# A change to a kernel

A Trainium2 kernel in raw Bass. Each change is traced through the code before it is run; then its result is given, and at the end why.

## The inputs

From the reference program:

~~~python
D_MODEL = 1024
BATCH = 1
SEQ = 1024
DEPTH = 1
CTX_LEN = 256
GRID_W = 64
NORM_EPS = 1e-6
ROPE_BASE = 10000.0
Q_BLOCK = 128
GDN_HEADS = 4
GDN_DK = 128
GDN_DV = 128
GDN_CHUNK = 64
CONV_W = 5
GDN_WIDTH = GDN_HEADS * GDN_DV
GDN_QK = GDN_HEADS * GDN_DK
GDN_CONV_CH = 2 * GDN_QK + GDN_WIDTH
GDN_COLS = GDN_CONV_CH + GDN_WIDTH + 4 * GDN_HEADS
MLA_HEADS = 4
MLA_Q_RANK = 256
MLA_KV_RANK = 128
MLA_NOPE = 64
MLA_ROPE = 32
MLA_V = 64
MLA_WIDTH = MLA_HEADS * MLA_V
MLA_COLS = MLA_Q_RANK + MLA_KV_RANK + MLA_ROPE + MLA_WIDTH
MLA_SCALE = (MLA_NOPE + MLA_ROPE) ** -0.5
DIFF_HEADS = 4
DIFF_QK = 32
DIFF_V = 64
DIFF_WIDTH = DIFF_HEADS * DIFF_V
DIFF_QK_COLS = DIFF_HEADS * 2 * DIFF_QK
DIFF_COLS = 2 * DIFF_QK_COLS + 2 * DIFF_WIDTH
DIFF_SCALE = DIFF_QK ** -0.5
MIX_WIDTH = GDN_WIDTH + MLA_WIDTH + DIFF_WIDTH
IN_COLS = GDN_COLS + MLA_COLS + DIFF_COLS
kernel_name = 'hybrid_parallel_groups_dit_block'
_drawn_inputs = setup_inputs
def setup_inputs(seed: int = 0) -> dict:
    key = jax.random.key(seed)
    ks = jax.random.split(key, 20)
    L = DEPTH
    def nrm(k, shape, s):
        return jax.random.normal(k, shape, jnp.float32) * s
    dt = jnp.exp(jax.random.uniform(ks[11], (L, 2, GDN_HEADS), jnp.float32,
                                    minval=math.log(1e-3), maxval=math.log(1e-1)))
    return {
        'x': nrm(ks[0], (BATCH, SEQ, D_MODEL), 1.0),
        'c': nrm(ks[1], (BATCH, D_MODEL), 1.0),
        'ctx': nrm(ks[2], (BATCH, CTX_LEN, D_MODEL), 1.0),
        'c_ctx': nrm(ks[3], (D_MODEL,), 1.0),
        'ada_w': nrm(ks[4], (L, D_MODEL, 3 * D_MODEL), 0.5 * D_MODEL ** -0.5),
        'ada_b': nrm(ks[5], (L, 3 * D_MODEL), 0.01),
        'pre_gain': 1.0 + nrm(ks[6], (L, D_MODEL), 0.02),
        'post_gain': 1.0 + nrm(ks[7], (L, D_MODEL), 0.02),
        'w_in': nrm(ks[8], (L, D_MODEL, IN_COLS), D_MODEL ** -0.5),
        'gdn_conv': nrm(ks[9], (L, CONV_W, GDN_CONV_CH), CONV_W ** -0.5),
        'gdn_a_log': jnp.log(jax.random.uniform(ks[10], (L, 2, GDN_HEADS), jnp.float32, minval=1.0, maxval=16.0)),
        'gdn_dt_bias': dt + jnp.log(-jnp.expm1(-dt)),
        'gdn_out_gain': 1.0 + nrm(ks[12], (L, GDN_DV), 0.02),
        'mla_q_gain': 1.0 + nrm(ks[13], (L, MLA_Q_RANK), 0.02),
        'mla_w_uq': nrm(ks[14], (L, MLA_Q_RANK, MLA_HEADS * (MLA_NOPE + MLA_ROPE)), MLA_Q_RANK ** -0.5),
        'mla_kv_gain': 1.0 + nrm(ks[15], (L, MLA_KV_RANK), 0.02),
        'mla_w_ukv': nrm(ks[16], (L, MLA_KV_RANK, MLA_HEADS * (MLA_NOPE + MLA_V)), MLA_KV_RANK ** -0.5),
        'diff_lambda': nrm(ks[17], (L, 4, DIFF_QK), 0.1),
        'diff_sub_gain': 1.0 + nrm(ks[18], (L, DIFF_V), 0.02),
        'w_out': nrm(ks[19], (L, MIX_WIDTH, D_MODEL), MIX_WIDTH ** -0.5),
    }
def setup_inputs(seed=0):
    import zlib
    import numpy as np
    out = dict(_drawn_inputs(seed))
    spreads = {}
    factors = {'ada_b': 4.635,
     'pre_gain': 6.936,
     'post_gain': 8.0,
     'gdn_out_gain': 8.0,
     'mla_q_gain': 8.0,
     'mla_w_uq': 3.785,
     'mla_kv_gain': 8.0,
     'diff_lambda': 8.0,
     'diff_sub_gain': 8.0}
    for name, (base, spread) in spreads.items():
        noise = np.random.default_rng([zlib.crc32(name.encode()), seed]).standard_normal(out[name].shape)
        drawn = base * np.exp(spread * noise) if base else spread * noise
        out[name] = __import__('jax').numpy.asarray(drawn.astype(out[name].dtype))
    for name, factor in factors.items():
        out[name] = (out[name] * factor).astype(out[name].dtype)
    return out
~~~

## The kernel

This version passes the check below. Parts that the changes do not touch are left out, as marked.

~~~python
import math
from contextlib import ExitStack
import numpy as np
import concourse.bass as bass
from concourse import mybir
F32 = mybir.dt.float32
ALU = mybir.AluOpType
ACT = mybir.ActivationFunctionType
AX = mybir.AxisListType
P = 128
D = 1024
KD = D // P
LAT, CTX = 1024, 256
TOK = LAT + CTX
NT = TOK // P
NLAT = LAT // P
SEG = 512
H = 4
# ... lines 19 to 32 left out
GDN_TILES = ["misc"] + ["k"] * H + ["q"] * H + ["v"] * H
# ... lines 34 to 51 left out
def hybrid_block(nc, x, ctx_in, cols_d, const_d, rope_d, ada_w, w_in, w_uq, w_ukv, w_out, out):
    es = ExitStack()
    with es:
# ... lines 55 to 58 left out
        def need(eng, s, n):
            if n > 0:
                eng.wait_ge(s, n)
        ps = es.enter_context(nc.psum_tensor("ps", [P, 8, SEG], F32))
# ... lines 63 to 68 left out
        arena = sb("arena", [P, ARENA_KB * 256])
        def view(kb, *shape):
            n = int(np.prod(shape))
            lo = int(kb * 256)
            assert lo + n <= ARENA_KB * 256
            v = arena[:, lo:lo + n]
            if len(shape) == 2:
                v = v.rearrange("p (a b) -> p a b", b=shape[1])
            if len(shape) == 3:
                v = v.rearrange("p (a b c) -> p a b c", b=shape[1], c=shape[2])
            return v
        def col(name, i=0, n=1):
            return cols[:, COLS[name][0] + i:COLS[name][0] + i + n]
        def cst(name):
            return const[:, CONSTS.index(name), :]
        def heads(ap):
            return ap.unsqueeze(1).broadcast_to([P, H, P])
        def per_head(ap):
            return ap.unsqueeze(2).broadcast_to([P, H, P])
        ident, ones = cst("ident"), cst("ones")
        small = sb("small", [P, 16 + 16 + 48 + 16 + 8 + 2 * NT + 6])
# ... lines 90 to 98 left out
        ssq = take(NT)
        rstd = take(NT)
# ... lines 101 to 112 left out
        kT = view(40, H, TOK)
        qT = view(60, H, LAT)
        k_tok = view(76, NT, H * P)
        v_tok = view(96, NT, H * P)
# ... lines 117 to 127 left out
        gates = sb("gates", [P, 16 * NT + 13 * 8 * NT])
        lg = gates[:, 0:16 * NT].rearrange("p (c n) -> p c n", n=16)
        def gate(i):
            lo = 16 * NT + i * 8 * NT
            return gates[:, lo:lo + 8 * NT].rearrange("p (c n) -> p c n", n=8)
        xa, na, en, sp, g_, beta, gam, tot, dtk, EG, EKD, GL, bek = [gate(i) for i in range(13)]
# ... lines 134 to 146 stand in the diff
        Vn = view(32, 2, H * P)
        Vs = view(36, 2, H * P)
        t2 = view(164, 2, H * P)
        Um = view(168, 2, H * P)
        o_acc = view(148, NLAT, H * P)
        o_sq = view(0, NLAT * H, P)
# ... lines 153 to 159 left out
        dv_tok = view(108, NT, H * DIFF_V)
# ... lines 161 to 169 left out
        V_tok = view(148, NT, H * MLA_V)
# ... lines 171 to 191 left out
        wo_sb = [view(164 + 4 * k, D) if k < 5 else view(72 + 4 * (k - 5), D) for k in range(KD)]
        y_buf = view(118, 2, D)
        x_buf = view(126, 2, D)
        y_junk = view(134, D)
        yst = sb("yst", [P, 2 * NLAT])
        names = """cols_in const_in rope_in uq_in x_in0 x_in1 x_in2 x_in3 ada_in0 ada_in1 ada_in2 w_in0 w_in1 w_in2
# ... lines 198 to 204 stand in the diff
        n_sq n_mm n_ln n_exp n_done mq_mm mq_ev mq_swap mq_t mq_c mq_done mk_mm mk_ev mk_rope mv_mm mv_ev kr_mm kr_t kr_c kr_done
        qz_done sc_mm mx_done p_exp l_inv w_done wt_mm wt_ev_a wt_ev_d pv_mm pv_ev d_sqd d_red d_ln d_exp d_norm ot_mm mix_b
        wo_in y_mm y_sq y_ln y_exp y_scaled x2_in0 x2_in1 y_out0 y_out1 y_added""".split()
        sm = {n: sem(n) for n in names}
        x_in = [sm[f"x_in{i}"] for i in range(4)]
        ada_in = [sm[f"ada_in{i}"] for i in range(3)]
# ... lines 211 to 216 left out
        NG = len(GDN_TILES)
# ... lines 218 to 220 left out
        def aux_jobs():
            jobs = []
            for i in range(NG + 3):
                if 0 <= i - 2 < NG and GDN_TILES[i - 2] in "qk":
                    for s, w in segments(ntok(GDN_TILES[i - 2])):
                        jobs.append(("ones", i - 2, s, w, i))
# ... lines 227 to 229 left out
                if 0 <= t < NG and GDN_TILES[t] == "misc":
                    jobs.append(("logits", t, 0, TOK, i))
                if 0 <= t < NG and GDN_TILES[t] in "kv":
# ... lines 233 to 235 left out
        AUX = aux_jobs()
        def aux_at(i, what):
            return [(j, a) for j, a in enumerate(AUX) if a[4] == i and a[0] in what]
        def head_of(t):
            return (t - 1) % H
        def y_of(t):
            kind = GDN_TILES[t]
            return {"q": lambda: qT[:, head_of(t), :], "k": lambda: kT[:, head_of(t), :],
                    "v": lambda: yv[t % 2]}[kind]()
        QKI = [t for t in range(NG) if GDN_TILES[t] in "qk"]
# ... lines 246 to 256 left out
        ROPED = [j for j, k in enumerate(REST_TILES) if k in ("dq", "dk")]
        ZT = [j for j, k in enumerate(REST_TILES) if k[0] == "z" or k == "dz"]
        CT = [j for j, k in enumerate(REST_TILES) if j not in ZT]
# ... lines 260 to 269 left out
        def _(sp):
# ... lines 271 to 285 left out
            for i in range(W_RING, NG):
                sp.wait_ge(sm["in_mm"], i - W_RING + 1)
# ... lines 288 to 290 left out
            sp.dma_start(hT_spill, arena[:, 0:KD * TOK]).then_inc(sm["spill"], 16)
            sp.wait_ge(sm["evac_done"], 1)
            sp.dma_start(kr_spill, misc[KR0:KR0 + MLA_ROPE, :]).then_inc(sm["spill_kr"], 16)
            for i in range(NG, NG + W_RING):
                sp.wait_ge(sm["in_mm"], min(i - W_RING + 1, NG))
                sp.dma_start(w_ring[:, i % W_RING, :, :], w_in[i]).then_inc(w_in_s[i % W_RING], 16)
            sp.wait_ge(sm["spill"], 16)
            sp.wait_ge(sm["spill_kr"], 16)
# ... lines 299 to 307 left out
            for i in range(NG + W_RING, len(TILES)):
                sp.wait_ge(sm["in2_mm"], i - W_RING + 1 - NG)
# ... lines 310 to 345 left out
        def project(pe, i, n, free_sem, free_n, done, parity=None):
            parity = i % 2 if parity is None else parity
            pe.wait_ge(w_in_s[i % W_RING], 16 * (i // W_RING + 1))
            if free_sem is not None:
                need(pe, free_sem, free_n)
# ... lines 351 to 366 left out
        def _(pe):
            mm, tr = nc.tensor.matmul, nc.tensor.transpose
# ... lines 369 to 378 left out
            def turn_mod(piece):
# ... lines 380 to 382 left out
                need(pe, sm["mod_add"], piece)
                for j in range(KD):
                    last = tr(ps[:, 2, 2 * j:2 * j + 2], mod_row[0:2, j * P:(j + 1) * P], ident[0:2, 0:2])
# ... lines 386 to 396 left out
            for i in range(2):
                last = mm(ps[:, i, :], ones, gp_diag[:, 4 * i:4 * i + 4, :], start=True, stop=True)
            last.then_inc(sm["gp_mm"], 1)
            for i in range(NG + 3):
                if i < NG:
# ... lines 402 to 405 left out
                    project(pe, i, ntok(GDN_TILES[i]), sm["evac_done"], i - 1, sm["in_mm"])
                for j, (_, t, s, w, _) in aux_at(i, ("ones",)):
                    if s == 0:
                        pe.wait_ge(sm["sq_done"], QKI.index(t) + 1)
                    wait_aux(pe, j)
                    mm(ps[:, 6 + j % 2, 0:w], ones, sqb[t % 2][:, s:s + w], start=True,
                       stop=True).then_inc(sm["aux_mm"], 1)
                for j, (what, t, s, w, _) in aux_at(i, ("gates", "turn", "logits")):
                    wait_aux(pe, j)
                    bank = 6 + j % 2
                    if what == "gates":
                        pe.wait_ge(sm["gt_d"], 4)
                        g8 = ps[:, bank, 0:8 * NT].rearrange("p (c n) -> p c n", n=8)
                        mm(g8[:, :, 0:4], cst("triu"), g_[:, :, 0:4], start=True, stop=True)
                        mm(g8[:, :, 4:8], cst("tril"), g_[:, :, 4:8], start=True, stop=True)
                        last = mm(ps[:, bank, 128:128 + 8 * NT].rearrange("p (c n) -> p c n", n=8), ones, g_,
                                  start=True, stop=True)
                    elif what == "logits":
                        for c in range(NT):
                            last = tr(ps[:, bank, 16 * c:16 * c + 16], misc[0:16, c * P:(c + 1) * P],
                                      ident[0:16, 0:16])
                    else:
                        if s == 0 and GDN_TILES[t] == "k":
                            pe.wait_ge(sm["fin_done"], QKI.index(t) + 1)
                        if s == 0:
                            pe.wait_ge(sm["silu_done"], t)
                        src = y_of(t)
# ... lines 433 to 485 stand in the diff
                    m = 2 * i + d
                    c = order[d][i]
                    cc = slice(c * P, (c + 1) * P)
                    if i == 0:
                        pe.wait_ge(sm["s_init"], 2)
                    need(pe, sm["s_upd"], m - 1)
                    lat_before = len([q for q in LATSTEP if q <= m - 2])
                    need(pe, sm["o1_done"], lat_before)
                    for h in range(H):
                        last = mm(ps[:, 4 * d, h * P:(h + 1) * P], kT[:, h, cc], S[:, d, h * P:(h + 1) * P],
                                  start=True, stop=True)
                    last.then_inc(sm["ks_mm"], 1)
                    if c < NLAT:
                        need(pe, sm["t2_done"], lat_before)
                        for h in range(H):
                            last = mm(ps[:, 4 * d + 3, h * P:(h + 1) * P], qT[:, h, cc], S[:, d, h * P:(h + 1) * P],
                                      start=True, stop=True)
                        last.then_inc(sm["qs_mm"], 1)
                for d in range(2):
# ... lines 505 to 507 left out
                    for h in range(H):
                        last = mm(ps[:, 4 * d + 1, h * P:(h + 1) * P], Um[:, d, h * P:(h + 1) * P],
                                  R[:, d, h * P:(h + 1) * P], start=True, stop=True)
                    last.then_inc(sm["tr4_mm"], 1)
                for d in range(2):
# ... lines 513 to 515 left out
                    for h in range(H):
                        last = mm(ps[:, 4 * d + 2, h * P:(h + 1) * P], k_tok[:, c, h * P:(h + 1) * P],
                                  Vs[:, d, h * P:(h + 1) * P], start=True, stop=True)
                    last.then_inc(sm["ds_mm"], 1)
                    if c < NLAT:
                        for h in range(H):
                            last = mm(ps[:, 4 * d, h * P:(h + 1) * P], QK[:, d * NLAT + c, h * P:(h + 1) * P],
# ... lines 523 to 525 left out
            for j in range(NR + 1):
                if j < NR:
# ... lines 528 to 535 left out
                    project(pe, NG + j, ntok(REST_TILES[j]), None, 0, sm["in2_mm"], parity=j % 2)
                for a, (kind, t, s, w, jj) in enumerate(AUX2):
                    if jj != j:
                        continue
                    need(pe, sm["aux2_read"], a - 1)
                    bank = 6 + a % 2
                    if kind == "za":
                        pe.wait_ge(sm["o_ready"], 1)
                        h = t - first_of["za"]
                        for c in range(w // P):
                            cc = s // P + c
# ... lines 547 to 595 left out
            for h in range(H):
                if h == 0:
                    pe.wait_ge(sm["mv_ev"], NT // 2)
# ... lines 599 to 694 left out
        def _(act):
# ... lines 696 to 728 left out
            A(GP[:, :], ps[:, 0:2, :], ACT.Copy).then_inc(sm["GP_done"], 1)
            def turned_out(i):
                for j, (what, t, s, w, _) in aux_at(i, ("turn", "logits")):
                    act.wait_ge(sm["aux_mm"], j + 1)
                    bank = 6 + j % 2
                    if what == "logits":
                        A(gates[:, 0:16 * NT], ps[:, bank, 0:16 * NT], ACT.Copy).then_inc(sm["aux_read"], 1)
# ... lines 736 to 738 left out
                    A(dst[:, s // P:(s + w) // P, h * P:(h + 1) * P],
                      ps[:, bank, 0:w].rearrange("p (c n) -> p c n", n=P), ACT.Copy,
                      scale=0.5 if GDN_TILES[t] == "v" else 1.0).then_inc(sm["aux_read"], 1)
            def gates_a(part):
                if part == 0:
                    act.wait_ge(sm["gt_d"], 2)
# ... lines 745 to 749 left out
                else:
                    act.wait_ge(sm["gt_d"], 7)
# ... lines 752 to 754 left out
            for i in range(NG + 3):
# ... lines 756 to 759 left out
                if i < NG:
                    act.wait_ge(sm["in_mm"], i + 1)
                    b = 3 * (i % 2)
                    if i == 0:
                        A(misc[:, 0:LAT], ps[:, b:b + 2, :], ACT.Copy)
                        A(misc[:, LAT:TOK], ps[:, b + 2, 0:CTX], ACT.Copy).then_inc(sm["evac_done"], 1)
                    else:
                        if i < 3:
                            act.wait_ge(sm["pad_done"], 6)
                        need(act, sm["conv_step"], 5 * (i - 2))
                        op = A(raw[i % 2][:, 2:2 + LAT], ps[:, b:b + 2, :], ACT.Copy)
                        if GDN_TILES[i] != "q":
                            op = A(raw[i % 2][:, CTX_RAW:CTX_RAW + CTX], ps[:, b + 2, 0:CTX], ACT.Copy)
                        op.then_inc(sm["evac_done"], 1)
                t = i - 1
                if 1 <= t < NG:
                    n = LAT if GDN_TILES[t] == "q" else CV_W
                    act.wait_ge(sm["conv_step"], 5 * t)
                    need(act, sm["silu_done"], t - 1)
                    A(ebuf[:, 0:n], cv[t % 2][:, 0:n], ACT.Tanh, scale=0.5).then_inc(sm["exp_done"], 1)
                jobs = aux_at(i, ("ones",))
                for j, (_, t, s, w, _) in jobs:
                    act.wait_ge(sm["aux_mm"], j + 1)
                    big = float(DK) if GDN_TILES[t] == "q" else 1.0
                    A(sqb[t % 2][:, s:s + w], ps[:, 6 + j % 2, 0:w], ACT.Ln, scale=big,
                      bias=eps_q if GDN_TILES[t] == "q" else eps_k).then_inc(sm["aux_read"], 1)
                if jobs:
                    j, (_, t, _, _, _) = jobs[-1]
                    n = ntok(GDN_TILES[t])
# ... lines 789 to 803 stand in the diff
                act.wait_ge(sm["qs_mm"], LATSTEP.index(m) + 1)
                need(act, sm["oa_done"], len([q for q in LATSTEP if q <= m - 2]))
                for h in range(H):
                    op = A(t2[:, d, h * P:(h + 1) * P], ps[:, 4 * d + 3, h * P:(h + 1) * P], ACT.Copy,
                           scale=EG[:, c, 4 * d + h:4 * d + h + 1])
# ... lines 809 to 814 left out
            for j, kind in enumerate(REST_TILES):
# ... lines 816 to 818 left out
                if j in ZT:
                    z = ZT.index(j)
                    need(act, sm["z_done"], z - 1)
                    A(zexp[:, z % 2, :], ps[:, b:b + 2, :], ACT.Tanh, scale=0.5).then_inc(sm["z_exp"], 1)
                    continue
                if kind == "dv":
                    need(act, sm["aux2_mm"], len([a for a in AUX2 if a[4] <= j]) if i else 0)
                dst = {"cq": lambda: cq[:, i, :], "ckv": lambda: ckv, "dq": lambda: dq[:, i, :],
                       "dk": lambda: dk[:, i, :], "dv": lambda: dvT}[kind]()
                op = A(dst[:, 0:LAT], ps[:, b:b + 2, :], ACT.Copy, scale=DIFF_SCALE if kind == "dq" else 1.0)
                if kind not in LAT_ONLY:
                    op = A(dst[:, LAT:TOK], ps[:, b + 2, 0:CTX], ACT.Copy)
# ... lines 831 to 841 left out
            for h in range(H):
                act.wait_ge(sm["mq_mm"], h + 1)
                b = 2 * (h % 2)
                A(QTm[0:MLA_QK, h, :], ps[0:MLA_QK, b:b + 2, :], ACT.Copy, scale=MLA_SCALE).then_inc(sm["mq_ev"], 1)
            for v in range(NT // 2):
                act.wait_ge(sm["mv_mm"], v + 1)
                A(V_tok[:, 2 * v:2 * v + 2, :], ps[:, v % 2, :].rearrange("p (a b) -> p a b", a=2),
                  ACT.Copy).then_inc(sm["mv_ev"], 1)
            for h in range(H):
                act.wait_ge(sm["mk_mm"], h + 1)
                b = 3 * (h % 2)
                A(KTm[0:MLA_NOPE, h, 0:LAT], ps[0:MLA_NOPE, b:b + 2, :], ACT.Copy)
                A(KTm[0:MLA_NOPE, h, LAT:TOK], ps[0:MLA_NOPE, b + 2, 0:CTX], ACT.Copy).then_inc(sm["mk_ev"], 1)
                if h == 0:
                    act.wait_ge(sm["kr_done"], 1)
                A(KTm[KR0:MLA_QK, h, :], krT[KR0:MLA_QK, :], ACT.Copy).then_inc(sm["mk_rope"], 1)
# ... lines 858 to 867 left out
            def turned(n, gi):
# ... lines 869 to 872 left out
                A(wT[:, n % 2, s:s + w], ps[:, 6, 0:w], ACT.Copy).then_inc(sm["wt_ev_a"], 1)
# ... lines 874 to 902 left out
        def _(dve):
# ... lines 904 to 954 left out
            V.tensor_tensor(gp_diag, ident.unsqueeze(1).broadcast_to([P, KD, P]),
                            gp_col.unsqueeze(2).broadcast_to([P, KD, P]), ALU.mult).then_inc(sm["diag_done"], 1)
            def gates_d0():
                logits_read = [j for j, a in enumerate(AUX) if a[0] == "logits"][0] + 1
                dve.wait_ge(sm["aux_read"], logits_read)
                V.tensor_tensor(xa, lg[:, :, 8:16], col("dt", 0, 8).unsqueeze(1).broadcast_to([P, NT, 8]),
                                ALU.add).then_inc(sm["gt_d"], 1)
                dve.wait_ge(sm["gt_d"], 1)
                V.scalar_tensor_tensor(out=na, in0=xa, scalar=-1.0, in1=xa, op0=ALU.mult,
                                       op1=ALU.max).then_inc(sm["gt_d"], 1)
                dve.wait_ge(sm["gt_a"], 4)
                V.scalar_tensor_tensor(out=sp, in0=xa, scalar=0.0, in1=en, op0=ALU.max,
                                       op1=ALU.add).then_inc(sm["gt_d"], 1)
                dve.wait_ge(sm["gt_d"], 3)
                V.scalar_tensor_tensor(out=g_, in0=sp, scalar=-1.0, in1=ea[:, :].unsqueeze(1).broadcast_to([P, NT, 8]),
                                       op0=ALU.mult, op1=ALU.mult).then_inc(sm["gt_d"], 1)
            def gates_d1():
                gj = [j for j, a in enumerate(AUX) if a[0] == "gates"][0]
                gb = 6 + gj % 2
                dve.wait_ge(sm["aux_mm"], gj + 1)
                V.tensor_copy(gam, ps[:, gb, 0:8 * NT].rearrange("p (c n) -> p c n", n=8)).then_inc(sm["gt_d"], 1)
                V.tensor_copy(tot, ps[:, gb, 128:128 + 8 * NT].rearrange("p (c n) -> p c n", n=8)).then_inc(sm["gt_d"], 1)
                dve.wait_ge(sm["gt_d"], 6)
                V.tensor_scalar(beta, beta, 1.0, None, ALU.add).then_inc(sm["aux_read"], 1)
                V.tensor_tensor(dtk, tot, gam, ALU.subtract).then_inc(sm["gt_d"], 1)
                dve.wait_ge(sm["aux_read"], gj + 1)
                dve.wait_ge(sm["gt_d"], 7)
                V.reciprocal(beta, beta).then_inc(sm["gt_d"], 1)
                dve.wait_ge(sm["gt_d"], 8)
                dve.wait_ge(sm["gt_a"], 7)
                V.tensor_tensor(bek, beta, EKD, ALU.mult).then_inc(sm["gt_d"], 1)
            for i in range(NG + 1):
# ... lines 987 to 990 left out
                if 1 <= i < NG:
                    n = LAT if GDN_TILES[i] == "q" else CV_W
                    dve.wait_ge(sm["evac_done"], i + 1)
                    need(dve, sm["silu_done"], i - 2)
# ... lines 995 to 1005 left out
                if 1 <= t < NG:
# ... lines 1007 to 1009 left out
                    if GDN_TILES[t] == "v" and t >= 2 and GDN_TILES[t - 2] == "v":
                        dve.wait_ge(sm["aux_mm"], max(j for j, a in enumerate(AUX) if a[1] == t - 2) + 1)
                    op = V.scalar_tensor_tensor(out=y[:, 0:LAT], in0=ebuf[:, 0:LAT], scalar=1.0,
                                                in1=cv[t % 2][:, 0:LAT], op0=ALU.add, op1=ALU.mult)
                    if GDN_TILES[t] != "q":
# ... lines 1015 to 1055 stand in the diff
            dve.wait_ge(sm["gt_d"], 9)
            for i in range(NT):
                for d in range(2):
                    m = 2 * i + d
                    c = order[d][i]
                    dve.wait_ge(sm["ks_mm"], m + 1)
# ... lines 1062 to 1064 left out
                    V.tensor_tensor(R[:, d, :], v_tok[:, c, :], R[:, d, :], ALU.subtract).then_inc(sm["r_done"], 1)
                for d in range(2):
# ... lines 1067 to 1071 left out
                    need(dve, sm["qkv_mm"], len([q for q in LATSTEP if q <= m - 2]))
# ... lines 1073 to 1086 left out
            V.tensor_reduce(o_stat[:, 0:NLAT * H], o_sq, AX.X, ALU.add).then_inc(sm["ostat_d"], 1)
            dve.wait_ge(sm["ostat_a"], 2)
            oa3 = o_acc.rearrange("p c (h n) -> p (c h) n", n=P)
            V.tensor_tensor(oa3, oa3, o_stat[:, NLAT * H:].unsqueeze(2).broadcast_to([P, NLAT * H, P]),
# ... lines 1091 to 1095 left out
            V.tensor_reduce(lamt[:, 0:2], lp, AX.X, ALU.add).then_inc(sm["lam_d"], 1)
# ... lines 1097 to 1104 left out
            for j in range(len(REST_TILES) + 1):
                if j < len(REST_TILES) and j in ZT:
# ... lines 1107 to 1109 left out
                    need(dve, sm["aux2_read"], len([e for e in AUX2 if e[0] == "za" and e[1] <= j - 2]))
# ... lines 1111 to 1162 left out
            V.tensor_tensor(lamt[:, 5:6], lamt[:, 1:2], lamt[:, 0:1], ALU.subtract).then_inc(sm["lam_d"], 1)
# ... lines 1164 to 1166 left out
            def row_max(n):
                for st in sets_of(n):
                    dve.wait_ge(sm["sc_mm"], st + 1)
                    b = 3 * (st % 2)
                    V.tensor_reduce(nmax[:, st:st + 1], ps[:, b:b + 3, :].rearrange("p a b -> p (a b)")[:, 0:TOK],
                                    AX.X, ALU.max, negate=True).then_inc(sm["mx_done"], 1)
# ... lines 1173 to 1206 left out
            def square(qb):
# ... lines 1208 to 1210 left out
                V.tensor_reduce(dss[:, 4 * qb:4 * qb + 4], d_sq, AX.X, ALU.add).then_inc(sm["d_red"], 1)
# ... lines 1212 to 1255 left out
        def _(pool):
            G = nc.gpsimd
            pool.wait_ge(sm["ada_mm"], 3)
            for r in raw:
                G.memset(r[:, 0:2], 0.0).then_inc(sm["pad_done"], 1)
                G.memset(r[:, LAT + 2:LAT + 6], 0.0).then_inc(sm["pad_done"], 1)
                G.memset(r[:, RAW_W - 2:RAW_W], 0.0).then_inc(sm["pad_done"], 1)
            for i in range(NG + 3):
                t = i - 1
                if 1 <= t < NG:
                    y = y_of(t)
                    if GDN_TILES[t] in "qk":
                        n = ntok(GDN_TILES[t])
                        pool.wait_ge(sm["silu_done"], t)
                        need(pool, sm["fin_done"], QKI.index(t) - 1)
                        G.tensor_tensor(sqb[t % 2][:, 0:n], y[:, 0:n], y[:, 0:n], ALU.mult).then_inc(sm["sq_done"], 1)
                t = i - 2
                if t in QKI:
                    n = ntok(GDN_TILES[t])
# ... lines 1275 to 1295 stand in the diff
                                    ).then_inc(sm["pool_w"], 1)
                    G.tensor_tensor(b["At"], b["E"][:, 4:8, :], per_head(beta[:, c, 4:8]), ALU.mult
# ... lines 1298 to 1323 stand in the diff
            G.memset(view(148, 16 * 256), 0.0).then_inc(sm["s_init"], 1)
            pool.wait_ge(sm["s_init"], 2)
            def h3(ap):
                return ap.rearrange("p (h n) -> p h n", n=P)
            for i in range(NT + 1):
                for d in range(2):
                    m = 2 * i + d
                    if i < NT:
                        c = order[d][i]
                        need(pool, sm["tr4_mm"], m - 1)
                        G.tensor_tensor(h3(Um[:, d, :]), h3(Q_all[:, c, :]), heads(cst("triu" if d == 0 else "tril")),
                                        ALU.mult).then_inc(sm["um_done"], 1)
                        need(pool, sm["s_upd"], m - 1)
                        G.tensor_tensor(h3(Sg[:, d, :]), h3(S[:, d, :]), per_head(GL[:, c, 4 * d:4 * d + 4]),
                                        ALU.mult).then_inc(sm["sg_done"], 1)
                    if m - 2 in LATSTEP:
# ... lines 1340 to 1342 left out
                        need(pool, sm["oa_done"], li)
                        G.tensor_tensor(o_acc[:, c, :], o_acc[:, c, :], t2[:, d, :], ALU.add
# ... lines 1345 to 1348 left out
            G.tensor_tensor(o_sq, oa, oa, ALU.mult).then_inc(sm["osq_done"], 1)
            for j, kind in enumerate(REST_TILES + [""]):
                if j - 1 in ROPED:
# ... lines 1352 to 1354 left out
                    a = max(q for q, e in enumerate(AUX2) if e[1] == t)
# ... lines 1356 to 1358 left out
                    G.tensor_tensor(dst, dst, rope[:, 0, :], ALU.mult).then_inc(sm["rope_done"], 1)
                    pool.wait_ge(sm["rope_done"], 2 * r + 1)
                    pool.wait_ge(sm["aux2_read"], a + 1)
                    G.tensor_tensor(dst, dst, rbuf, ALU.add).then_inc(sm["rope_done"], 1)
# ... lines 1363 to 1365 left out
            for k in range(2):
                G.tensor_tensor(cq_sq[:, k, :], cq[:, k, :], cq[:, k, :], ALU.mult).then_inc(sm["n_sq"], 1)
            G.tensor_tensor(kv_sq, ckv, ckv, ALU.mult).then_inc(sm["n_sq"], 1)
            for qb in range(NLAT):
# ... lines 1370 to 1375 left out
                for i in range(2):
                    G.tensor_tensor(dqz[qb % 2][:, 4 * i:4 * i + 4, :],
                                    dq[:, i, qb * P:(qb + 1) * P].unsqueeze(1).broadcast_to([P, 4, P]),
                                    col("quad", 0, 4).unsqueeze(2).broadcast_to([P, 4, P]),
# ... lines 1380 to 1450 left out
~~~

## The check

Each version is built for the chip and then run in the instruction-level simulator with its race detector on. The run must end, and the outputs must be finite and agree with the reference within bounds. A version can fail by a data race, a semaphore race, a deadlock, NaN or inf, wrong values, a read of memory that it has not written, or a refusal by the build. The simulator fills memory that was never written with NaN and refuses most reads of bytes that still belong to an earlier tile.

## Change 1, to the kernel above

~~~diff
--- before.py
+++ after.py
@@ -134,13 +134,13 @@
         ea = sb("ea", [P, 8])
         Q_all = view(0, NT, H * P)
         QK = view(116, 2 * NLAT, H * P)
-        wk = [20, 30]
-        def inv_buf(s):
-            b = wk[s]
-            c = 164 + 4 * s
-            return {"gbc": view(b, 8, P), "M": view(b, H, P), "N": view(b + 2, H, P), "E": view(b + 4, 8, P),
-                    "At": view(b + 8, H, P), "P": view(c, H, P), "X": view(c + 2, H, P), "tmp": view(c + 2, H, P)}
-        iv = [inv_buf(0), inv_buf(1)]
+        INVERSES = [[0, 1, 2, 3], [4, 5, 6, 7], [8, 9]]
+        def inv_buf(b):
+            return {"gbc": view(b, 8, P), "M": view(b, H, P), "N": view(b + 2, H, P), "tmp": view(b, H, P),
+                    "At": view(b + 4, H, P), "E": view(b + 6, 8, P), "P": view(b + 6, H, P), "X": view(b + 8, H, P)}
+        iv = [inv_buf(b) for b in (20, 30, 148, 158)]
+        def inv_index(g, lev, s):
+            return 6 * sum(len(q) for q in INVERSES[:g]) + lev * len(INVERSES[g]) + s
         S = view(20, 2, H * P)
         Sg = view(24, 2, H * P)
         R = view(28, 2, H * P)
@@ -198,7 +198,7 @@
         setup c_exp c_one c_rec c_silu ada_mm row_read mod_turn mod_add mod_A gp_done ssq_done rs_done xn_done xT_mm hT_dve hT_act
         diag_done gp_mm GP_done in_mm evac_done conv_step exp_done silu_done sq_done aux_mm aux_read rn_done
         fin_done pad_done misc_out spill spill_kr gt_d gt_a
-        gbc_done pre_mm ex_done e_done pool_w at_done qk_done pool_q tr_mm p_done mn_done x_mm xs_done pq_mm upd
+        gbc_done gb_mm pre_mm ex_done e_done pool_w at_done qk_done q_step tr_mm p_done mn_done x_mm xs_done pq_mm upd
         s_init um_done sg_done ks_mm qs_mm r_done tr4_mm vv_done ds_mm qkv_mm s_upd t2_done o1_done oa_done
         osq_done ostat_d ostat_a o_ready hT_back kr_back in2_mm z_exp z_done c_evac aux2_mm aux2_read
         raw_cos rope_t rope_done lam_d lam_a
@@ -433,53 +433,55 @@
                         for c in range(w // P):
                             last = tr(ps[:, bank, c * P:(c + 1) * P], src[:, s + c * P:s + (c + 1) * P], ident)
                     last.then_inc(sm["aux_mm"], 1)
-            for pair in range(NT // 2):
-                for s in range(2):
-                    c = 2 * pair + s
-                    b = 4 * s
+            for g, group in enumerate(INVERSES):
+                for s, c in enumerate(group):
                     pe.wait_ge(sm["gbc_done"], c + 1)
-                    if pair == 0:
-                        need(pe, sm["aux_read"], len(AUX))
-                    need(pe, sm["upd"], 2 * (((pair - 1) * 6 + 5) * 2 + s + 1))
+                    if g == 0:
+                        pe.wait_ge(sm["aux_read"], len(AUX))
+                        pe.wait_ge(sm["evac_done"], NG)
+                    for d in range(2):
+                        for h in range(H):
+                            last = mm(ps[:, 2 * s + d, h * P:(h + 1) * P], iv[s]["gbc"][:, 4 * d + h, :],
+                                      cst("triu") if d == 0 else cst("tril"), start=True, stop=True)
+                    last.then_inc(sm["gb_mm"], 1)
+                for s, c in enumerate(group):
                     cc = slice(c * P, (c + 1) * P)
+                    pe.wait_ge(sm["ex_done"], 8 * (c + 1))
                     for h in range(H):
-                        mm(ps[:, b, h * P:(h + 1) * P], kT[:, h, cc], kT[:, h, cc], start=True, stop=True)
+                        last = mm(ps[:, 2 * s, h * P:(h + 1) * P], kT[:, h, cc], kT[:, h, cc], start=True, stop=True)
                     if c < NLAT:
                         for h in range(H):
-                            mm(ps[:, b + 1, h * P:(h + 1) * P], kT[:, h, cc], qT[:, h, cc], start=True, stop=True)
-                    for d in range(2):
-                        for h in range(H):
-                            last = mm(ps[:, b + 2 + d, h * P:(h + 1) * P], iv[s]["gbc"][:, 4 * d + h, :],
-                                      cst("triu") if d == 0 else cst("tril"), start=True, stop=True)
+                            last = mm(ps[:, 2 * s + 1, h * P:(h + 1) * P], kT[:, h, cc], qT[:, h, cc],
+                                      start=True, stop=True)
                     last.then_inc(sm["pre_mm"], 1)
-                for s in range(2):
-                    c = 2 * pair + s
-                    pe.wait_ge(sm["pool_q"], 2 * (c + 1))
+                for s, c in enumerate(group):
+                    pe.wait_ge(sm["q_step"], 2 * (c + 1))
                     for h in range(H):
-                        last = tr(ps[:, 4 * s, h * P:(h + 1) * P], Q_all[:, c, h * P:(h + 1) * P], ident)
+                        last = tr(ps[:, 2 * s, h * P:(h + 1) * P], Q_all[:, c, h * P:(h + 1) * P], ident)
                     last.then_inc(sm["tr_mm"], 1)
                 for lev in range(6):
-                    for s in range(2):
-                        c = 2 * pair + s
-                        n = (pair * 6 + lev) * 2 + s
+                    for s, c in enumerate(group):
+                        n = inv_index(g, lev, s)
+                        pe.wait_ge(sm["mn_done"], 2 * n + 1)
+                        for h in range(H):
+                            last = mm(ps[:, 2 * s, h * P:(h + 1) * P], iv[s]["At"][:, h, :], iv[s]["M"][:, h, :],
+                                      start=True, stop=True)
+                        last.then_inc(sm["x_mm"], 1)
+                    for s, c in enumerate(group):
+                        n = inv_index(g, lev, s)
+                        pe.wait_ge(sm["xs_done"], n + 1)
                         pe.wait_ge(sm["mn_done"], 2 * n + 2)
+                        if lev < 5:
+                            for h in range(H):
+                                last = mm(ps[:, 2 * s, h * P:(h + 1) * P], iv[s]["N"][:, h, :], iv[s]["X"][:, h, :],
+                                          start=True, stop=True)
+                            last.then_inc(sm["pq_mm"], 1)
                         if lev == 0:
                             pe.wait_ge(sm["qk_done"], 2 * min(c + 1, NLAT))
                         for h in range(H):
-                            last = mm(ps[:, 4 * s + 1, h * P:(h + 1) * P], iv[s]["At"][:, h, :], iv[s]["M"][:, h, :],
+                            last = mm(ps[:, 2 * s + 1, h * P:(h + 1) * P], iv[s]["X"][:, h, :], iv[s]["N"][:, h, :],
                                       start=True, stop=True)
-                        last.then_inc(sm["x_mm"], 1)
-                    for s in range(2):
-                        n = (pair * 6 + lev) * 2 + s
-                        pe.wait_ge(sm["xs_done"], n + 1)
-                        if lev < 5:
-                            for h in range(H):
-                                mm(ps[:, 4 * s + 2, h * P:(h + 1) * P], iv[s]["N"][:, h, :], iv[s]["X"][:, h, :],
-                                   start=True, stop=True)
-                        for h in range(H):
-                            last = mm(ps[:, 4 * s + 3, h * P:(h + 1) * P], iv[s]["X"][:, h, :], iv[s]["N"][:, h, :],
-                                      start=True, stop=True)
-                        last.then_inc(sm["pq_mm"], 1)
+                        last.then_inc(sm["pq_mm"], 1 if lev < 5 else 2)
             pe.wait_ge(sm["upd"], 2 * 60)
             for i in range(NT):
                 for d in range(2):
@@ -789,15 +791,26 @@
                     act.wait_ge(sm["aux_read"], j + 1)
                     A(sqb[t % 2][:, 0:n], sqb[t % 2][:, 0:n], ACT.Exp, scale=-0.5).then_inc(sm["rn_done"], 1)
                 turned_out(i)
-            for pair in range(NT // 2):
-                for s in range(2):
-                    c = 2 * pair + s
+            for g, group in enumerate(INVERSES):
+                for s, c in enumerate(group):
+                    if g == 0:
+                        act.wait_ge(sm["gt_d"], 9)
+                        act.wait_ge(sm["in_mm"], NG)
+                        act.wait_ge(sm["aux_mm"], len(AUX))
+                        act.wait_ge(sm["fin_done"], len(QKI))
+                        act.wait_ge(sm["spill"], 16)
+                        act.wait_ge(sm["spill_kr"], 16)
+                    else:
+                        act.wait_ge(sm["upd"], 2 * (inv_index(g - 1, 5, s) + 1))
+                    A(iv[s]["gbc"], g_[:, c, :].unsqueeze(2).broadcast_to([P, 8, P]), ACT.Copy
+                      ).then_inc(sm["gbc_done"], 1)
+                for s, c in enumerate(group):
                     act.wait_ge(sm["ex_done"], 8 * (c + 1))
                     A(iv[s]["E"], iv[s]["E"], ACT.Exp).then_inc(sm["e_done"], 1)
-                for s in range(2):
-                    c = 2 * pair + s
+                for s, c in enumerate(group):
                     act.wait_ge(sm["tr_mm"], c + 1)
-                    A(iv[s]["P"], ps[:, 4 * s, :], ACT.Copy).then_inc(sm["p_done"], 1)
+                    act.wait_ge(sm["qk_done"], 2 * min(c + 1, NLAT))
+                    A(iv[s]["P"], ps[:, 2 * s, :], ACT.Copy).then_inc(sm["p_done"], 1)
             for m in LATSTEP:
                 i, d = m // 2, m % 2
                 c = order[d][i]
@@ -1015,41 +1028,45 @@
                         op = V.scalar_tensor_tensor(out=y[:, LAT:TOK], in0=ebuf[:, CTX_CV:CTX_CV + CTX], scalar=1.0,
                                                     in1=cv[t % 2][:, CTX_CV:CTX_CV + CTX], op0=ALU.add, op1=ALU.mult)
                     op.then_inc(sm["silu_done"], 1)
-            for pair in range(NT // 2):
-                for s in range(2):
-                    c = 2 * pair + s
-                    dve.wait_ge(sm["pre_mm"], c + 1)
+            for g, group in enumerate(INVERSES):
+                for s, c in enumerate(group):
+                    dve.wait_ge(sm["gb_mm"], c + 1)
                     for d in range(2):
                         for h in range(H):
                             V.scalar_tensor_tensor(
-                                out=iv[s]["E"][:, 4 * d + h, :], in0=ps[:, 4 * s + 2 + d, h * P:(h + 1) * P],
+                                out=iv[s]["E"][:, 4 * d + h, :], in0=ps[:, 2 * s + d, h * P:(h + 1) * P],
                                 scalar=gam[:, c, 4 * d + h:4 * d + h + 1], in1=cst("neg_f" if d == 0 else "neg_b"),
                                 op0=ALU.subtract, op1=ALU.min).then_inc(sm["ex_done"], 1)
-                for s in range(2):
-                    c = 2 * pair + s
+                for s, c in enumerate(group):
+                    kk = ps[:, 2 * s, :].rearrange("p (h n) -> p h n", n=P)
+                    qk = ps[:, 2 * s + 1, :].rearrange("p (h n) -> p h n", n=P)
+                    Qc = Q_all[:, c, :].rearrange("p (h n) -> p h n", n=P)
                     dve.wait_ge(sm["pool_w"], 3 * (c + 1))
-                    V.tensor_tensor(iv[s]["At"], ps[:, 4 * s, :].rearrange("p (h n) -> p h n", n=P), iv[s]["At"],
-                                    ALU.mult).then_inc(sm["at_done"], 1)
+                    dve.wait_ge(sm["pre_mm"], c + 1)
+                    V.tensor_tensor(iv[s]["At"], kk, iv[s]["At"], ALU.mult).then_inc(sm["at_done"], 1)
+                    dve.wait_ge(sm["at_done"], c + 1)
+                    V.tensor_tensor(Qc, iv[s]["At"], heads(cst("sib1")), ALU.mult).then_inc(sm["q_step"], 1)
+                    dve.wait_ge(sm["q_step"], 2 * c + 1)
+                    V.tensor_tensor(Qc, heads(ident), Qc, ALU.subtract).then_inc(sm["q_step"], 1)
                     if c < NLAT:
                         for d in range(2):
-                            V.tensor_tensor(QK[:, d * NLAT + c, :].rearrange("p (h n) -> p h n", n=P),
-                                            ps[:, 4 * s + 1, :].rearrange("p (h n) -> p h n", n=P),
+                            V.tensor_tensor(QK[:, d * NLAT + c, :].rearrange("p (h n) -> p h n", n=P), qk,
                                             iv[s]["E"][:, 4 * d:4 * d + 4, :], ALU.mult).then_inc(sm["qk_done"], 1)
                 for lev in range(6):
-                    for s in range(2):
-                        n = (pair * 6 + lev) * 2 + s
+                    for s, c in enumerate(group):
+                        n = inv_index(g, lev, s)
                         dve.wait_ge(sm["x_mm"], n + 1)
-                        V.tensor_tensor(iv[s]["X"], ps[:, 4 * s + 1, :].rearrange("p (h n) -> p h n", n=P),
+                        V.tensor_tensor(iv[s]["X"], ps[:, 2 * s, :].rearrange("p (h n) -> p h n", n=P),
                                         heads(cst(f"sib{LEVELS[lev + 1]}")), ALU.mult).then_inc(sm["xs_done"], 1)
-                    for s in range(2):
-                        c = 2 * pair + s
-                        n = (pair * 6 + lev) * 2 + s
-                        dve.wait_ge(sm["pq_mm"], n + 1)
+                    for s, c in enumerate(group):
+                        n = inv_index(g, lev, s)
                         if lev < 5:
+                            dve.wait_ge(sm["pq_mm"], 2 * n + 1)
                             V.tensor_tensor(iv[s]["P"], iv[s]["P"],
-                                            ps[:, 4 * s + 2, :].rearrange("p (h n) -> p h n", n=P),
+                                            ps[:, 2 * s, :].rearrange("p (h n) -> p h n", n=P),
                                             ALU.subtract).then_inc(sm["upd"], 1)
-                        V.tensor_tensor(Q_all[:, c, :], Q_all[:, c, :], ps[:, 4 * s + 3, :],
+                        dve.wait_ge(sm["pq_mm"], 2 * n + 2)
+                        V.tensor_tensor(Q_all[:, c, :], Q_all[:, c, :], ps[:, 2 * s + 1, :],
                                         ALU.subtract).then_inc(sm["upd"], 1 if lev < 5 else 2)
             def h3(ap):
                 return ap.rearrange("p (h n) -> p h n", n=P)
@@ -1275,21 +1292,8 @@
                     y = y_of(t)
                     pool.wait_ge(sm["rn_done"], QKI.index(t) + 1)
                     G.tensor_tensor(y[:, 0:n], y[:, 0:n], sqb[t % 2][:, 0:n], ALU.mult).then_inc(sm["fin_done"], 1)
-            for pair in range(NT // 2):
-                for s in range(2):
-                    c = 2 * pair + s
-                    if pair == 0:
-                        pool.wait_ge(sm["gt_d"], 9)
-                        pool.wait_ge(sm["in_mm"], NG)
-                        pool.wait_ge(sm["spill"], 16)
-                        pool.wait_ge(sm["spill_kr"], 16)
-                    if pair > 0:
-                        pool.wait_ge(sm["upd"], 2 * (((pair - 1) * 6 + 5) * 2 + s + 1))
-                    G.tensor_tensor(iv[s]["gbc"], ones.unsqueeze(1).broadcast_to([P, 8, P]),
-                                    g_[:, c, :].unsqueeze(2).broadcast_to([P, 8, P]), ALU.mult
-                                    ).then_inc(sm["gbc_done"], 1)
-                for s in range(2):
-                    c = 2 * pair + s
+            for g, group in enumerate(INVERSES):
+                for s, c in enumerate(group):
                     b = iv[s]
                     pool.wait_ge(sm["e_done"], c + 1)
                     G.tensor_tensor(b["tmp"], b["E"][:, 0:4, :], per_head(beta[:, c, 0:4]), ALU.mult
@@ -1298,26 +1302,19 @@
                                     ).then_inc(sm["pool_w"], 1)
                     pool.wait_ge(sm["pool_w"], 3 * c + 2)
                     G.tensor_tensor(b["At"], b["At"], b["tmp"], ALU.add).then_inc(sm["pool_w"], 1)
-                for s in range(2):
-                    c = 2 * pair + s
-                    b = iv[s]
-                    Qc = Q_all[:, c, :].rearrange("p (h n) -> p h n", n=P)
-                    pool.wait_ge(sm["at_done"], c + 1)
-                    G.tensor_tensor(Qc, b["At"], heads(cst("sib1")), ALU.mult).then_inc(sm["pool_q"], 1)
-                    pool.wait_ge(sm["pool_q"], 2 * c + 1)
-                    G.tensor_tensor(Qc, heads(ident), Qc, ALU.subtract).then_inc(sm["pool_q"], 1)
                 for lev in range(6):
-                    for s in range(2):
-                        c = 2 * pair + s
-                        n = (pair * 6 + lev) * 2 + s
+                    for s, c in enumerate(group):
+                        n = inv_index(g, lev, s)
                         b = iv[s]
                         mask = heads(cst(f"alt{LEVELS[lev + 1]}"))
                         Qc = Q_all[:, c, :].rearrange("p (h n) -> p h n", n=P)
                         if lev == 0:
                             pool.wait_ge(sm["p_done"], c + 1)
                         else:
-                            pool.wait_ge(sm["upd"], 2 * (n - 2) + 2)
+                            pool.wait_ge(sm["upd"], 2 * (n - len(group)) + 1)
                         G.tensor_tensor(b["M"], b["P"], mask, ALU.mult).then_inc(sm["mn_done"], 1)
+                        if lev > 0:
+                            pool.wait_ge(sm["upd"], 2 * (n - len(group)) + 2)
                         G.tensor_tensor(b["N"], Qc, mask, ALU.mult).then_inc(sm["mn_done"], 1)
             pool.wait_ge(sm["upd"], 2 * 60)
             G.memset(view(20, 4 * 256), 0.0).then_inc(sm["s_init"], 1)
~~~

### Trace

1. Hunks in order.
 - Layout: `wk` and the 164+ buffers go. Four slots at KB 20, 30, 148, 158 replace them, with `INVERSES` and `inv_index`.
 - Names: `gb_mm` is added and `pool_q` becomes `q_step`.
 - PE: the gate matmul splits off as `gb_mm`. Each slot has banks 2s and 2s+1. `pq_mm` counts two per index, and `mn_done` is waited in halves.
 - ACT: it builds `gbc` and takes over the start waits. The P copy gains a `qk_done` wait.
 - DVE: it takes the two `Qc` steps. Its P update and Q update wait separately.
 - Pool: it loses `gbc` and `Qc`, and M and N wait separately.

2. Layout. `view(kb, ...)` counts 256 floats per KB, so [8,P] is 4 KB and [H,P] is 2 KB. In a slot at b: `gbc` b..b+4, M and `tmp` b..b+2, N b+2..b+4, `At` b+4..b+6, E b+6..b+10, P b+6..b+8, X b+8..b+10. The slots cover 20-40 and 148-168. `Q_all` ends at 20, `kT` starts at 40, and `QK` is 116-148. The old buffers reached 172, so the arena is large enough.

3. What occupied these bytes at the first `gbc` write? KB 0-40 is spilled as hT: `in_mm` NG and `spill` 16 are now waited by ACT. Lines 117 to 127, which place the convolution buffers, are left out, so 148-168 may hold some of them.
 - ACT waits `aux_mm` len(AUX). The last v turn waits `silu_done` t, and DVE raises that in tile order, so all uses of `raw`, `cv` and `ebuf` precede it.
 - `fin_done` len(QKI) covers Pool's reads of `sqb`. `spill_kr` covers the DMA's read of `misc`, and `aux_mm` the transpose of it.
 - `o_acc` and `t2` occupy 148-168 during the scan, so prefetched `w_ring` data that must outlive the scan cannot sit there.
 On the printed lines the range is dead.

4. Start of PE, group 0. Slots use banks 0-7. Banks 0-5 were projection banks, evacuated by ACT: `pe.wait_ge(sm["evac_done"], NG)`. Banks 6 and 7 were aux banks: `aux_read` len(AUX). Both are waited before the first `gb_mm`. `gt_d` reaches 4 in `gates_d0`, then 5 to 9 in `gates_d1`, so 9 is reachable before ACT's wait.

5. Removed Pool start waits: `gt_d` 9, `in_mm`, `spill`, `spill_kr`. Pool's first access is now after `e_done` 1, which follows `ex_done` 8, `gb_mm` 1, `gbc_done` 1 and the ACT waits. Pool's `beta` read and DVE's `Qc` writes in 0-20 inherit that chain.

6. Preparation, c=0, s=0. PE writes banks 0 and 1, and `gb_mm`=1. DVE writes E eight times, and `ex_done`=8. PE waits `8 * (c + 1)` before kk overwrites bank 0 and qk bank 1. Pool writes `tmp` over `gbc`, whose PE read ended at `gb_mm`. DVE waits `pool_w` 3 and `pre_mm` 1, makes `At`, waits `at_done` 1, writes `Qc`, waits `q_step` 1, writes `Qc` again. The two same-engine read-after-writes have waits. `tr` waits `q_step` 2, hence kk has been read before bank 0 is replaced.

7. Can P destroy E while it is needed? P covers E's first half. DVE's `QK` products read it, and ACT waits `qk_done` 2*min(c+1, 8). Pool's reads precede `at_done`, hence `tr_mm`. X covers the second half; its write waits `x_mm`, which follows `mn_done`, `p_done` and that same `qk_done`. For c=8 and 9 the bound is 16, reached, and `QK` is not written.

8. Level 0, n=0. Pool M waits `p_done` 1, giving `mn_done` 1; N gives 2. The `p_done` chain includes `q_step`, so N's `Qc` is final. PE waits 2n+1=1 and writes bank 0, whose `tr` result ACT has copied. DVE writes X, `xs_done`=1. PE waits that and `mn_done` 2, then rewrites bank 0 with N·X (`pq_mm`=1). X·N goes to bank 1 after `qk_done`, so qk has been read (`pq_mm`=2). DVE reads bank 0 after 1 and bank 1 after 2. PE writing bank 1 while DVE reads bank 0 is on different banks.

9. Level 1, s=2, group of four: n=6, previous n=2. M waits `upd` 2*2+1=5: indices 0 and 1 give 4, and index 2's P update gives 5. N waits 6, the Q update. M's old value was read by `x_mm` index 2, before `pq_mm` 5. N's old value was last read before `pq_mm` 6, which the `upd` 6 increment awaited. The x matmul's bank 4 was read by the P update; bank 5 is rewritten after `mn_done` 14, after Q's read.

10. Level 5, group 0, s=3: n=23. PE skips N·X and increments `pq_mm` by 2, from 46 to 48. DVE waits 48, and `upd` goes from 46 to 48. ACT's next `gbc` for s=3 waits 2*(23+1)=48. For g=1, `inv_index` starts at 24; for g=2 at 48. The last index is 48+5*2+1=59, so `upd` ends at 120, as the scan's `2 * 60` wait requires.

11. Group turn, slot reuse. `gbc` overwrites M and N after that `upd` wait; PE's last reads preceded it. `At`, E and the banks are rewritten only after `gbc_done`. With two slots in group 2, indices 8 and 9 reuse slots 0 and 1; `upd` 2*(24+20+0+1)=90 for s=0 is the right total.

12. Could the split loops deadlock? PE runs all `gb_mm`, all `pre_mm`, all `tr`, then per level all x, then all pq. DVE runs ex, then At/Qc/QK per slot, then the same level order. Pool's N of slot 0 waits only on the prior level's Q update, whose matmul PE issues before this level's x. ACT does all `gbc`, all exponentials, then P; none waits for a later ACT item. No cycle.

13. Legality. ACT's Copy reads `g_` with a zero step and writes SBUF. DVE's `At` and `QK` products have one PSUM input each. Pool touches SBUF only. The `Qc` operands start at partition 0. Is any old name left? `pool_q` has no printed use remaining; left-out lines are not guessed at. One net semaphore is added, and the printed names number roughly 150, below the 256 on the core, of which some are reserved.

14. Scan handover: `S`, `o_acc` and `t2` now overlap slots 0, 2 and 3. Pool's memsets wait `upd` 120, and PE waits it before the scan matmuls, so `t2` and R follow. The arithmetic is the same as before: `ident` minus masked `At`, same masks and levels.

15. Weighing: no printed path leaves an access unordered, a count short, or a bank doubly used. The riskiest new access is ACT's `gbc` write at KB 148-162 over former convolution buffers, closed by `act.wait_ge(sm["aux_mm"], len(AUX))` with `fin_done`. The forecast is a pass, with residual doubt over the unprinted layout.

Verdict before the run: it passes the check (chance of passing: 86 in 100).

### Result

The version passed the check.

## Why change 1 passed

A near version failed with a data race:

~~~text
RaceCondition: Single-core race (core 0)
WRITE(arena) without proper synchronization with prior op READ(arena) which is Pool instruction #26, but this WRITE is only synchronized with Pool instructions through #25.
Prior Instruction I-8817 :  PL TensorTensor wait:S[rn_done]>=7 out=[dt.float32@arena_set+17408:[[47104, 128], [1, 1024]]] in=[dt.float32@arena_set+17408:[[47104, 128], [1, 1024]], dt.float32@arena_set+37404:[[47104, 128], [1, 1024]]] op=AluOpType.mult  update:S[fin_done]++1
[cut]
~~~

From that version to this one:

~~~diff
--- before.py
+++ after.py
@@ -798,4 +798,5 @@
                         act.wait_ge(sm["in_mm"], NG)
                         act.wait_ge(sm["aux_mm"], len(AUX))
+                        act.wait_ge(sm["fin_done"], len(QKI))
                         act.wait_ge(sm["spill"], 16)
                         act.wait_ge(sm["spill_kr"], 16)
~~~

The riskiest move is `gbc`: ACT now writes it, at KB 148 and 158 for slots 2 and 3. Former scratch still lies there. The near version's message shows the Pool multiply of `fin_done` reading `qT` at 17408 (KB 68, head 2) and a second operand at 37404, covering 37404 to 38428 floats. That is `sqb`, as `sqb[t % 2][:, 0:n]` shows. Slot 2's `gbc` covers 37888 to 38912, so they overlap; the printed part of the message names no writing instruction, but this is the only ACT write of group 0 that meets that range.

ACT's other waits do not cover that read. `aux_mm` at len(AUX) implies every "ones" matmul and thus the `sq_done` squares, but the "k" turns wait `fin_done` only up to four, and the last square waits it up to six by `need(pool, sm["fin_done"], QKI.index(t) - 1)`; the last two q multiplies, the seventh and eighth, stay open. The message agrees: the write is synchronized through Pool #25 only, and the read is #26.

`act.wait_ge(sm["fin_done"], len(QKI))` requires all eight. It also gives PE a finished `qT`. In the old kernel Pool wrote `gbc` itself after its own multiplies, at KB 20 and 30, and the 164 and 168 buffers lie above this `sqb` range.

The rule is in the code and message: a write needs a completed wait that covers every earlier reader on another engine.

On a chip. No chip run of this version is shown, and a pass in the simulator leaves that open.

The trace in hindsight. Step 3 decided it, with `fin_done` len(QKI) covering "Pool's reads of `sqb`"; the near run confirms that this line is needed. Step 15 puts `aux_mm` first, though alone it does not cover the last two q multiplies, and its "KB 148-162" takes in 152-158, where no `gbc` lies: the two are 148-152 and 158-162. The other counts hold on recount: index 59, `upd` 120 and 90, `mn_done` 14. Step 3's account of dead bytes rested partly on left-out lines 117 to 127; the pass settles that doubt for the simulator, and the message places this `sqb` buffer at 37404.

To carry over. When a write moves from one engine to another and its buffer is relocated over old scratch, list each former reader of those bytes and check that the new writer's waits cover that reader's last completion, and do not rest on a neighbouring semaphore that covers only some of them.
